# A change to a kernel

A Trainium2 kernel in Tile. Each change is traced through the code before it is run; then its result is given, and at the end why.

## The inputs

From the reference program:

~~~python
D_MODEL = 1024
BATCH = 1
SEQ = 256
DEPTH = 1
MLA_HEADS = 8
MLA_NOPE = 64
MLA_ROPE = 32
MLA_V = 64
MLA_QK = MLA_NOPE + MLA_ROPE
MLA_Q_RANK = 256
MLA_KV_RANK = 128
RET_HEADS = 4
RET_DK = 64
RET_DV = 128
CHUNK = 128
Q_BLOCK = 128
D_FF = 4 * D_MODEL
ROPE_BASE = 10000.0
EPS = 1e-5
MLA_WIDTH = MLA_HEADS * MLA_V
RET_WIDTH = RET_HEADS * RET_DV
MIX_WIDTH = MLA_WIDTH + RET_WIDTH
ALPHA = (2.0 * DEPTH) ** 0.25
BETA = (8.0 * DEPTH) ** -0.25
IN_SPLITS = (MLA_Q_RANK, MLA_KV_RANK, MLA_ROPE,
             RET_HEADS * RET_DK, RET_HEADS * RET_DK, RET_WIDTH, RET_WIDTH)
IN_WIDTH = sum(IN_SPLITS)
IN_OFFSETS = tuple(int(v) for v in np.cumsum(IN_SPLITS)[:-1])
N_META = 16
DN_HEADS = 4
DN_HEAD_DIM = 128
DN_WIDTH = DN_HEADS * DN_HEAD_DIM
DN_CONV = 4
DN_CHUNK = 64
SB_HEADS = 8
SB_HEAD_DIM = 64
SB_WIDTH = SB_HEADS * SB_HEAD_DIM
SB_BLOCK = 128
N_BRANCH = 2
IN_COLS = 4 * DN_WIDTH + 2 * DN_HEADS + 3 * SB_WIDTH + N_BRANCH * D_MODEL
COL_DN_V0 = 2 * DN_WIDTH
def setup_inputs(seed=0):
    out = dict(first_inputs(seed))
    for name, value in second_inputs(seed + 1).items():
        if name != "x":
            out[name + "_2"] = value
    return out
def setup_inputs(seed=0):
    import zlib
    import numpy as np
    out = dict(_drawn_inputs(seed))
    spreads = {}
    factors = {'b_ada': 5.507,
     'mla_q_norm': 8.0,
     'w_uq': 5.159,
     'mla_kv_norm': 8.0,
     'ret_gn_g': 8.0,
     'ret_gn_b': 33.669,
     'ln2_b': 2.765,
     'meta_tokens_2': 4.302,
     'b_gate_2': 8.0,
     'dn_a_log_2': 4.862,
     'dn_norm_g_2': 8.0,
     'ln1_b_2': 2.687,
     'router_group_b_2': 28.537,
     'router_expert_b_2': 32.023,
     'ln2_b_2': 2.852}
    for name, (base, spread) in spreads.items():
        noise = np.random.default_rng([zlib.crc32(name.encode()), seed]).standard_normal(out[name].shape)
        drawn = base * np.exp(spread * noise) if base else spread * noise
        out[name] = __import__('jax').numpy.asarray(drawn.astype(out[name].dtype))
    for name, factor in factors.items():
        out[name] = (out[name] * factor).astype(out[name].dtype)
    return out
~~~

## The kernel

This version passes the check below. Parts that the changes do not touch are left out, as marked.

~~~python
import math
from functools import partial
from itertools import chain, cycle
from contextlib import ExitStack, nullcontext
import numpy as np
import concourse.bass as bass
from concourse import mybir
F32 = mybir.dt.float32
F32R = mybir.dt.float32r
I32 = mybir.dt.int32
AF = mybir.ActivationFunctionType
ALU = mybir.AluOpType
AX = mybir.AxisListType
P = 128
D = 1024
KD = D // P
T = 256
META = 16
TM = T + META
NH = 8
DFF = 4096
# ... lines 22 to 28 stand in the diff
RMS_EPS = 1e-6
ALPHA = 2.0 ** 0.25
NEG = -1e30
# ... lines 32 to 42 stand in the diff
CONSTS = {}
def _pack(parts, table):
    off, out = 0, []
    for name, a in parts:
        table[name] = (off, a.shape[1])
        off += a.shape[1]
        out.append(a)
    return np.ascontiguousarray(np.concatenate(out, axis=1))
def shape_constants():
# ... lines 52 to 100 left out
    first = [
# ... lines 102 to 109 left out
    third = [
        ("strict", (r < c).astype(f)),
        ("before4", np.tile(before(4), (P, 1))), ("before8", np.tile(before(8), (P, 1))),
        ("iota", np.tile(np.arange(1, CAP + 1, dtype=f), (P, 1))),
        ("tie", np.tile(-np.arange(NR, dtype=f), (P, 1))), ("tiec", -i[:, None].astype(f)),
        ("number", (i[:, None] + STATIC).astype(f)),
    ]
    second += [(f"lev{n}", m) for n, m in enumerate(levels)]
    return eye, _pack(first, CONSTS), _pack(second, CONSTS), _pack(third, CONSTS), hm
def layout(inp):
# ... lines 120 to 138 left out
    out["cols"] = _pack(parts, COLS)
    rows = [a["ln_in_g"], a["ln_in_b"], a["ln1_g"][0], a["ln1_b"][0], a["ln2_g"][0], a["ln2_b"][0],
            a["ln_emb_g_2"], a["ln_emb_b_2"], a["ln1_g_2"][0], a["ln1_b_2"][0], a["ln2_g_2"][0], a["ln2_b_2"][0]]
    out["rows"] = np.ascontiguousarray(np.stack(rows))
# ... lines 143 to 145 left out
    for n, v in enumerate((b_ada[2], b_ada[5])):
        brow[n, 0] = v[:512]
        brow[n, 64] = v[512:]
    for i, v in enumerate((b_ada[3], b_ada[4])):
# ... lines 150 to 152 left out
    def slabs(w, kc, n):
        r, c = w.shape[0] // (kc * P), w.shape[1] // n
# ... lines 155 to 187 left out
    gu = np.concatenate([a["expert_w_gate_2"][0].reshape(NE, D, FE), a["expert_w_up_2"][0].reshape(NE, D, FE)], axis=2)
    out["w_gu"] = slabs(gu.reshape(NE * D, 2 * FE), 4, 2 * FE).reshape(NE, 2, P, 2048)
    w = a["expert_w_down_2"][0].reshape(NE, 2, P, 2, 512).transpose(0, 2, 3, 1, 4)
    out["w_down"] = np.ascontiguousarray(w.reshape(NE, P, 2048))
    out["ident"], out["const1"], out["const2"], out["const3"], out["headmask"] = shape_constants()
    return out
class Core:
    def __init__(self, tc, es, ap, out, probe=None):
        self.tc, self.nc, self.ap, self.out = tc, tc.nc, ap, out
# ... lines 197 to 202 stand in the diff
        self.kp = self.pool(es, "keep")
    def pool(self, es, name, side=None):
        return es.enter_context(self.tc.tile_pool(name=name, bufs=1, side=side, reuse_waits="tile"))
    def psum(self, **streams):
        self.streams = {n: cycle(b) for n, b in streams.items()}
    def ps(self, name, ring="D"):
        self.n += 1
        return self.pp.tile([P, 512], F32, tag=f"bank{next(self.streams[ring])}", name=f"{name}_{self.n}", bufs=1)
    def work(self, shape, name, ring=None, dt=F32):
        self.n += 1
        if ring is None:
            ring = min(r for r in self.rings if isinstance(r, int) and r >= 4 * math.prod(shape))
        sp, rings = (self.sp, self.rings) if ring in self.rings else self.lasting
        return sp.tile([P] + list(shape), dt, tag=f"ring{ring}", name=f"{name}_{self.n}", bufs=rings[ring])
    def keep(self, shape, name, bufs, dt=F32):
        self.n += 1
        return self.kp.tile([P] + list(shape), dt, tag=name, name=f"{name}_{self.n}", bufs=bufs)
    def small(self, n=8, dt=F32):
        self.n += 1
        return self.sm.tile([P, n], dt, tag=f"s{n}", name=f"s{n}_{self.n}", bufs=24 if n <= 8 else 64 // n)
    def col(self, name, i=0, n=1):
        o, _ = COLS[name]
        return self.cols[:, o + i:o + i + n]
    def const(self, name):
        o, n = CONSTS[name]
        return self.cst[:, o:o + n]
    def load_consts(self, name):
        n = self.ap[name].shape[1]
# ... lines 231 to 235 left out
    def load(self, src, kc, n):
        t = self.raw(kc * n)
        self.nc.sync.dma_start(t, src)
# ... lines 239 to 244 left out
    def piece(self, parts, t, i, size, pool):
# ... lines 246 to 249 left out
        wp, bufs = (self.wx, 1) if self.wx and self.cuts % (SPLITS + 1) == 0 else (self.wp, SPLITS)
        h, l = (wp.tile([P, 1024], F32R, tag=x, name=f"{x}_{self.n}", bufs=bufs) for x in ("hi", "lo"))
# ... lines 252 to 254 left out
        parts.append((h, l))
    def pieces(self, parts, n):
        def get(k, cols):
            at = k * n + cols.start
            h, l = parts[at // 1024]
            o = at % 1024
            c = slice(o, o + cols.stop - cols.start)
            return h[:, c], l[:, c]
        return get
    def slab(self, src, kc, n):
        return self.split(self.load(src, kc, n), kc, n)
    def mm3(self, out, sh, sl, mh, ml, first, last):
        mm = self.nc.tensor.matmul
        mm(out, sh, mh, start=first, stop=False)
# ... lines 269 to 278 stand in the diff
        nc.vector.tensor_scalar(v[:, :n], var, eps, None, op0=ALU.add)
        r = self.small()
        nc.gpsimd.tensor_tensor(r[:, :n], v[:, :n], self.mhalf[:, :n], op=ALU.pow)
        return r[:, :n]
    def stats(self, src, rows=P, out=None):
        nc = self.nc
        self.n += 1
        st = self.sm.tile([P, 2, 6], F32, tag="bn", name=f"bn_{self.n}", bufs=4)
        for i in range(2):
            nc.vector.bn_stats(st[:rows, i, :], src[:rows, i * 512:(i + 1) * 512])
        s = self.small()
        nc.vector.bn_aggr(s[:rows, 0:2], st[:rows])
        nc.vector.tensor_scalar(s[:rows, 2:3], s[:rows, 1:2], EPS, None, op0=ALU.add)
        r = s[:rows, 3:4] if out is None else out
        nc.gpsimd.tensor_tensor(r, s[:rows, 2:3], self.mhalf[:rows, 0:1], op=ALU.pow)
        return s[:rows, 0:1], r
    def norm(self, out, src, rows=P, scalar=False):
        nc = self.nc
        mean, r = self.stats(src, rows)
        if scalar:
            b = self.small()[:rows, 0:1]
            nc.vector.scalar_tensor_tensor(b, mean, -1.0, r, op0=ALU.mult, op1=ALU.mult)
            nc.scalar.activation(out[:rows], src[:rows], AF.Identity, bias=b, scale=r)
        else:
            nc.vector.tensor_scalar(out[:rows], src[:rows], mean, r, op0=ALU.subtract, op1=ALU.mult)
    def spread(self, out, src, nm):
        nc = self.nc
        v, sq = self.small(), self.work([D], "sq", 2048, dt=mybir.dt.bfloat16)
        nc.scalar.activation(sq, src, AF.Square, bias=nm, accum_out=v[:, 0:1])
        nc.vector.tensor_scalar(v[:, 1:2], v[:, 0:1], 1.0 / D, EPS, op0=ALU.mult, op1=ALU.add)
        return nc.gpsimd.tensor_tensor(out, v[:, 1:2], self.mhalf[:, 0:1], op=ALU.pow).ins
    def norm_affine(self, out, src, g, b):
        nc = self.nc
        mean, r = self.stats(src)
        nc.vector.scalar_tensor_tensor(out, src, mean, g, op0=ALU.subtract, op1=ALU.mult)
        nc.vector.scalar_tensor_tensor(out, out, r, b, op0=ALU.mult, op1=ALU.add)
    def row(self, i, name, ring=None):
        t = self.work([D], name, ring)
        self.nc.sync.dma_start(t, self.ap["rows"][i:i + 1, :].to_broadcast([P, D]))
        return t
    def setup(self):
        nc, ap = self.nc, self.ap
        self.xin = [self.work([D], "x") for t in range(2)]
        self.cols = self.cp.tile([P, ap["cols"].shape[1]], F32, name="cols")
        nc.sync.dma_start(self.cols, ap["cols"])
# ... lines 324 to 326 left out
        self.ident = self.cp.tile([P, P], F32, name="ident")
        nc.scalar.dma_start(self.ident, ap["ident"])
# ... lines 329 to 338 left out
        self.xh = [self.work([D], "xh", "xh") for t in range(2)]
        for t in range(2):
            self.norm(self.xh[t], self.xin[t])
# ... lines 342 to 348 left out
    def masks(self):
        self.nc.scalar.copy(self.identr, self.ident)
        self.nc.scalar.copy(self.amask, self.const("amask"))
# ... lines 352 to 364 left out
    def angles(self):
# ... lines 366 to 371 left out
        inv, ph = self.const("inv"), self.const("phase")
# ... lines 373 to 389 left out
    def split_act(self, hi, lo, f):
        self.nc.vector.tensor_copy(hi, f)
        return self.nc.vector.tensor_tensor(lo, f, hi.bitcast(F32), op=ALU.subtract).ins
# ... lines 393 to 399 left out
    def proj_in(self):
        nc, ap = self.nc, self.ap
        acc = [self.ps("acc", "acc") for _ in range(6)]
        self.hT = [self.keep([KD, TM], f"hT{s}", 1, dt=F32R) for s in "hl"]
        hh, hl = self.hT
        def modulated(k):
# ... lines 406 to 412 left out
            rows = self.work([256], "adarow")
            copied = nc.scalar.copy(rows, pa[:, :256]).ins
            for j in range(2):
                self.mm(pa[:, 256 + j:257 + j], rows[:, j * P:(j + 1) * P], self.sel4)
# ... lines 417 to 422 left out
            px = self.ps("xT")
            for t in range(2):
                self.transpose(px[:, t * P:(t + 1) * P], self.xh[t][:, k * P:(k + 1) * P])
# ... lines 426 to 432 left out
        for k in range(KD):
            if k < KD - 1:
                last = modulated(k + 1)
                nxt = weights(k + 1)
# ... lines 437 to 456 left out
    def first_mixers(self, qc, krp, rr, sg, res):
        nc, ap = self.nc, self.ap
        hh, hl = self.hT
# ... lines 460 to 475 left out
        sq = self.work([3, T], "sq")
        nc.scalar.activation(sq, qc[:, 0:3, :], AF.Square)
        psum = self.ps("ss", "ret")
# ... lines 479 to 522 left out
        for _ in chain(ret, ada):
            pass
        return gt1
    def mla(self, i, uq, ukv, ch, cl, kr, vt):
        nc = self.nc
        scale = 96.0 ** -0.5
# ... lines 529 to 588 left out
    def retention(self, rr, rv, sg):
# ... lines 590 to 603 left out
        for h in range(4):
            rows = slice(64 * (h % 2), 64 * (h % 2) + 64)
# ... lines 606 to 615 left out
        on = [self.work([4, P], "on", "ret") for _ in range(2)]
# ... lines 617 to 637 left out
        for i in range(2):
# ... lines 639 to 643 left out
            for j in range(2):
                h = 2 * i + j
                nc.scalar.activation(f[:, h, :], pt[:, j * T:(j + 1) * T], AF.Identity, bias=self.col("gn_b", h),
                                     scale=self.col("gn_g", h))
        nc.vector.tensor_tensor(f, f, sg, op=ALU.mult)
        self.split_act(self.mT[1][:, 0], self.mT[1][:, 1], f)
    def gate_row(self, gt, n):
# ... lines 651 to 665 left out
        rows = self.work([512], "gtrow", "ada")
        nc.vector.tensor_tensor(rows, pa, br, op=ALU.add)
        for nh in range(2):
            pg = self.ps("gtb")
            self.mm(pg, self.const("bc")[:, nh * P:(nh + 1) * P], rows)
            nc.scalar.copy(gt[:, nh * 512:(nh + 1) * 512], pg)
    def mod2(self):
# ... lines 673 to 682 left out
        rows = self.work([512], "gtrow", "ada")
        nc.vector.tensor_tensor(rows, pa, br, op=ALU.add)
        self.gain = self.row(2, "rowg")
        for i in range(2):
            pg = self.ps("gtb")
# ... lines 688 to 702 left out
    def residuals(self, row, xh, ring=None):
# ... lines 704 to 712 left out
    def out_part(self, py, mT, t, w, j, first, last, halves=(0, 1)):
# ... lines 714 to 719 left out
    def attend_out(self, gt1, res):
        nc, ap = self.nc, self.ap
        mT = [[m[:, s, k, :] for s in range(2)] for m in self.mT for k in range(4)]
        py = [[self.ps("y", "acc") for _ in range(2)] for _ in range(2)]
# ... lines 724 to 747 left out
        for _ in range(4):
# ... lines 749 to 752 left out
        for _ in gate:
# ... lines 754 to 756 left out
        self.xh = res
# ... lines 758 to 763 left out
    def feed_forward(self, gt2):
        nc, ap = self.nc, self.ap
        hh, hl = self.hT
        load = lambda i: self.load(ap["w_ff1"][i], KD, 256)
        acc = [[self.ps("ff", "acc") for _ in range(2)] for _ in range(2)]
        nf = DFF // 256
        hidden = {}
        def first(n):
# ... lines 772 to 778 left out
            sq = self.work([512], "ffs")
# ... lines 780 to 794 left out
        for i in range(nf):
            last = first(i)
            if i == 2:
                res = self.xh
# ... lines 799 to 814 left out
        def split(after=None):
# ... lines 816 to 819 left out
        hh, hl = self.hT
# ... lines 821 to 828 left out
        xh = [self.keep([D], "xh", 2) for t in range(2)]
        self.re, diag = self.rs[:, 4:6], {}
        split()
        for t in range(2):
# ... lines 833 to 842 left out
            last = self.spread(rs[:, 0:1], res[t], s[:, 2:3])
# ... lines 844 to 851 left out
        self.xh = xh
# ... lines 853 to 875 left out
        return diag, self.nc.gpsimd.tensor_tensor(diag, self.ident, r.to_broadcast([P, P]), op=ALU.mult).ins
# ... lines 877 to 884 left out
    def embed(self):
        nc, ap = self.nc, self.ap
        hh, hl = (a.bitcast(F32) for a in self.hT)
# ... lines 888 to 906 left out
    def project(self, w, out, n=slice(0, TM)):
        last = None
        for last in self.products(w, out, n):
            pass
        return last
    def products(self, w, out, n=slice(0, TM)):
        hh, hl = self.hT
# ... lines 914 to 929 left out
            pd = [self.ps("dn") for _ in range(2)]
# ... lines 931 to 994 left out
    def inverse(self, N, rows, heads, terms, ring, Y=None):
# ... lines 996 to 1035 left out
    def delta_meta(self, q):
# ... lines 1037 to 1046 left out
        sq, ss = self.work([P], "sqm"), self.small()
# ... lines 1048 to 1091 left out
    def delta_chunk(self, c, q):
# ... lines 1093 to 1104 left out
        sq, ss = self.work([4, P], "sq", "T"), self.small()
# ... lines 1106 to 1126 left out
        last = v4(pr)[:, :, P - 1]
# ... lines 1128 to 1130 left out
        nc.vector.tensor_tensor(kd, last, d, op=ALU.subtract)
# ... lines 1132 to 1151 left out
        for h in range(4):
            sq = self.work([P], "sqq", 512)
# ... lines 1154 to 1161 left out
    def delta_step(self, c, q, before):
# ... lines 1163 to 1198 left out
        sq, ms, v = self.work([4, P], "osq", "O"), self.small()[:, :4], self.small()[:, :4]
        nc.scalar.activation(sq, o, AF.Square)
        nc.vector.tensor_reduce(ms, sq, axis=AX.X, op=ALU.add)
# ... lines 1202 to 1239 left out
    def stick(self):
# ... lines 1241 to 1244 left out
        def logits(h):
            rows = slice(64 * (h % 2), 64 * (h % 2) + 64)
# ... lines 1247 to 1313 left out
        self.psum(dn="234501", D="67")
# ... lines 1315 to 1324 left out
        self.psum(dn="234", sb="501", D="67")
# ... lines 1326 to 1342 left out
        for _ in fill:
# ... lines 1344 to 1347 left out
    def gates(self, i):
        pg = self.ps("gate")
# ... lines 1350 to 1354 left out
    def branches(self):
        nc, ap = self.nc, self.ap
        src = []
# ... lines 1358 to 1386 left out
    def mix_out(self):
        nc, ap = self.nc, self.ap
        res = self.xh
        mT = self.mT
        py = [[self.ps("y", "acc") for _ in range(2)] for _ in range(2)]
# ... lines 1392 to 1398 left out
        pl = self.ps("logits", "gu")
        pl = [pl[:, 64 * t:64 * t + 36] for t in range(2)]
        def turn(t, i):
# ... lines 1402 to 1405 left out
            self.turned = nc.scalar.copy(hr[t][:, 4 * i:4 * i + 4, :], px.rearrange("p (k t) -> p k t", k=4)).ins
        def logits(t, i):
            for k in range(4 * i, 4 * i + 4):
                self.mm(pl[t], hr[t][:, k, :], self.wr[:, k, :], k == 0, k == KD - 1)
        def norm(t):
            mean, r = self.stats(res[t], out=self.rs[:, 6 + t:7 + t])
            nc.vector.tensor_scalar(res[t], res[t], mean, r, op0=ALU.subtract, op1=ALU.mult)
        between = {(1, 0, 3): [(turn, 0, 0)], (1, 1, 2): [(turn, 0, 1), (norm, 0)],
                   (1, 1, 3): [(logits, 0, 0), (logits, 0, 1), (self.choose, 0, pl[0]), (turn, 1, 0)]}
        for t in range(2):
            for nh in range(2):
                n = slice(nh * 512, (nh + 1) * 512)
                for j in range(2, 4):
                    for f, *a in between.get((t, nh, j), ()):
                        f(*a)
                    self.out_part(py[t], mT, t, ws[j - 2], j, False, j == 3, [nh])
                nc.vector.tensor_tensor(res[t][:, n], res[t][:, n], py[t][nh], op=ALU.add)
# ... lines 1423 to 1425 left out
        self.places(0)
        logits(1, 1)
        norm(1)
        return res, pl
    def router(self):
# ... lines 1431 to 1435 left out
        for i, w in enumerate((wb, self.wr)):
            nc.vector.tensor_reduce(sums[:, i, :], w.rearrange("p k n -> p n k"), axis=AX.X, op=ALU.add)
        pb = self.ps("router", "dn")
# ... lines 1439 to 1444 left out
    def route_tiles(self):
# ... lines 1446 to 1449 left out
        self.place, self.differ = two(g[:, 0:64]), g[:, 64:128]
        self.mask, self.el, self.rk = two(self.identr[:, 0:64]), self.ones[:, 0:32], f[:, 112:120]
        self.cst, self.sums = self.cst3, [self.cp.tile([P, 8], F32, name=f"sums{t}") for t in range(2)]
    def choose(self, t, pl):
# ... lines 1454 to 1456 left out
        nc.vector.scalar_tensor_tensor(lg, pl, self.rs[:, 6 + t:7 + t], self.smallrow[:, 8:44], op0=ALU.mult, op1=ALU.add)
        def rank(r, l, n):
# ... lines 1459 to 1461 left out
            tt(d, d, self.const(f"before{n}"), op=ALU.is_gt)
            red(r, m, axis=AX.X, op=ALU.add)
        rank(oh, lg[:, 0:4], 4)
        nc.vector.tensor_scalar(oh, oh, 0.0, None, op0=ALU.is_equal)
        ge = lambda a: a.rearrange("p (g e) -> p g e", g=4)
        group = oh[:, :, None].to_broadcast([P, 4, 8])
        tt(ge(self.el), ge(lg[:, 4:36]), group, op=ALU.mult)
# ... lines 1469 to 1471 left out
        return tt(ge(self.mask[:, t, :]), group, self.chosen[:, t, None, :].to_broadcast([P, 4, 8]), op=ALU.mult).ins
    def counts(self, t):
        if not t:
            self.pc = self.ps("place")
# ... lines 1476 to 1479 left out
    def places(self, t):
        self.nc.vector.scalar_tensor_tensor(self.place[:, t, :], self.pc[:, 32 * t:32 * t + 32], 1.0,
                                            self.mask[:, t, :].bitcast(F32), op0=ALU.add, op1=ALU.mult)
    def weigh(self):
# ... lines 1484 to 1507 left out
        self.pick = self.picks(self.comb, STATIC)
        nc.scalar.activation(self.small()[:, 0:1], self.comb[:, 0, 0:1], AF.Silu)
    def picks(self, comb, n):
        nc = self.nc
        w = 2 * P + 2 * n
        pick = self.work([2, 2 * P + 2 * NR], "pick", "pick", dt=F32R)[:, :, :w]
        ends = slice(0, P), slice(w - P, w)
        for t in range(2):
            nc.scalar.copy(pick[:, t, ends[1 - t]], self.ident)
            nc.scalar.activation(pick[:, t, ends[t]], self.ident, AF.Copy, scale=0.0)
        self.split_weights(pick, comb, n)
        return pick
    def split_weights(self, pick, comb, n):
        for t in range(2):
            h, l = (pick[:, t, P + n * i:P + n * i + n] for i in range(2))
            self.split_act(h, l, comb[:, t, 0:n])
    def ranking(self):
        nc = self.nc
        pm = self.ps("count")
        for t in range(2):
            self.mm(pm[:, :NE], self.onesr, self.mask[:, t, :], t == 0, t == 1)
        pc = self.ps("countc")
        for t in range(2):
            self.mm(pc[:NR, 0:2], self.mask[:, t, STATIC:], self.onesr[:, 0:2], t == 0, t == 1)
        self.key = self.work([NR], "key", 512)
        nc.vector.scalar_tensor_tensor(self.key, pm[:, STATIC:NE], float(NE), self.const("tie"), op0=ALU.mult, op1=ALU.add)
        c = self.small()
        nc.vector.tensor_copy(c[:NR, 1:2], pc[:NR, 0:1])
        nc.vector.scalar_tensor_tensor(c[:NR, 0:1], c[:NR, 1:2], float(NE), self.const("tiec")[:NR], op0=ALU.mult, op1=ALU.add)
        one = self.work([NR], "one", 512)[:NR]
        nc.vector.scalar_tensor_tensor(one, self.key[:NR], c[:NR, 0:1], self.ones[:NR, 64:64 + NR], op0=ALU.is_ge,
                                       op1=ALU.mult, accum_out=c[:NR, 2:3])
        perm = self.work([NR], "perm", 512)[:NR]
        nc.vector.tensor_scalar(perm, self.const("iota")[:NR, 0:NR], c[:NR, 2:3], None, op0=ALU.is_equal)
        self.most = self.small()
        nc.vector.tensor_reduce(self.most[:, 0:1], pm[:, :NE], axis=AX.X, op=ALU.max)
        yield
        pp = self.ps("ranked")
        self.mm(pp[0:1, 0:NR], self.const("number")[:NR], perm)
        self.mm(pp[0:1, 32:32 + NR], c[:NR, 1:2], perm)
        pt = self.ps("turned")
        for i, a in enumerate((self.place, self.comb)):
            for t in range(2):
                self.transpose(pt[:NR, (2 * i + t) * P:(2 * i + t + 1) * P], a[:, t, STATIC:])
        self.ids = self.work([NR], "ids", 512, dt=I32)
# ... lines 1553 to 1559 stand in the diff
        for i in range(4):
            self.mm(pr[:, 32 * i:32 * i + NR], turned[:, i, :], perm)
        self.ranked, comb = (self.work([2, NR], n, 512) for n in ("place", "comb"))
        for i, a in enumerate((self.ranked, comb)):
            nc.vector.tensor_copy(a, pr[:, 64 * i:64 * i + 64].rearrange("p (t n) -> p t n", t=2)[:, :, 0:NR])
        self.pick2 = self.picks(comb, NR)
        yield
    def moe(self, xh, pl):
        nc, ap = self.nc, self.ap
        hh, hl = self.hm = [self.keep([2, D], f"hT{s}", 1, dt=F32R) for s in "hl"]
        low = lambda eng, t, n: eng.tensor_tensor(hl[:, t, n], xh[t][:, n], hh[:, t, n].bitcast(F32), op=ALU.subtract)
        half = [slice(nh * 512, (nh + 1) * 512) for nh in range(2)]
        nc.scalar.copy(hh[:, 0], xh[0])
        low(nc.gpsimd, 0, slice(0, D))
        with self.tc.issue_after(self.turned):
            for n in half:
                nc.scalar.copy(hh[:, 1, n], xh[1][:, n])
        last = self.choose(1, pl[1])
# ... lines 1578 to 1588 stand in the diff
        rows = []
        for n in half:
            rows.append([self.work([512], f"row{x}", 2048) for x in "gb"])
            for r, x in enumerate(rows[-1]):
                nc.sync.dma_start(x, ap["rows"][8 + r:9 + r, n].to_broadcast([P, 512]))
        def residual(nh):
            n, (g, b) = half[nh], rows[nh]
            with self.tc.issue_after(self.turned):
# ... lines 1597 to 1603 stand in the diff
        at = lambda e: (lambda: slice(e, e + 1))
        def ranked(r):
            def get():
# ... lines 1607 to 1665 stand in the diff
                return g, [self.expert_part(ap["w_down"][e], eng) for e in before], at
            d = [self.expert_slot() for e in before]
            for nh in range(2):
                n = slice(nh * 1024, (nh + 1) * 1024)
                for a, e in zip(d, before):
                    (eng or self.nc.sync).dma_start(a[:, n], ap["w_down"][e, :, n].rearrange("o p n -> p (o n)"))
            d = [a.rearrange("p (k n) -> p k n", k=4) for a in d]
        return g, d, at
    def expert_slot(self, dt=F32):
        self.slots += 1
        at = self.slots % (EXP_SLOTS + self.raw_slots + MORE_SLOTS) - EXP_SLOTS
        if 0 <= at < self.raw_slots:
            return self.raw()
        pool, n = (self.ep, EXP_SLOTS) if at < 0 else (self.ex, MORE_SLOTS)
        return pool.tile([P, 2048], dt, tag="expert", name=f"expert_{self.slots}", bufs=n)
    def expert_part(self, src, eng=None):
# ... lines 1682 to 1705 stand in the diff
                for j in range(2):
# ... lines 1707 to 1722 stand in the diff
                pt = self.ps("PT")
                self.mm(pt[:, 0:wd], pl[0][:, s], pick[:, 0, :], True, False)
                self.mm(pt[:, 0:wd], pl[1][:, s], pick[:, 1, :], False, True)
                PT = self.work([2, P], "PT", "PT", dt=F32R)
# ... lines 1727 to 1748 stand in the diff
        a = self.work([FE], "a")
        nc.scalar.activation(a, pg[:, :FE], AF.Silu)
        nc.vector.tensor_tensor(a, pg[:, FE:], a, op=ALU.mult)
        pa = self.ps("aT")
        for j in range(2):
            self.transpose(pa[:, j * P:(j + 1) * P], a[:, j * P:(j + 1) * P])
        aT = self.work([2, P], "aT")
        self.turned = nc.vector.tensor_copy(aT, pa[:, :T].rearrange("p (j s) -> p j s", j=2)).ins
        return aT
    def down(self, aT, dn, nh):
        n = len(dn)
        py = self.ps("dn")
        for j in range(2):
            for e in range(n):
                r = slice(P // n * e, P // n * (e + 1))
                self.mm(py[r, :], aT[:, j, r], dn[e][:, 2 * nh + j, :], j == 0, j == 1)
        return py
    def weighted(self, py, w):
        nc = self.nc
        yh, yl = (self.work([512], f"y{s}", dt=F32R) for s in "hl")
        nc.scalar.mul(yh, py, w[:, 0:1])
        nc.vector.scalar_tensor_tensor(yl, py, w[:, 0:1], yh.bitcast(F32), op0=ALU.mult, op1=ALU.subtract)
        return yh, yl
    def scatter(self, PT, y, nh, acc, first, last):
        yh, yl = y
        for a in (yh, yl):
            for t in range(2):
                self.mm(acc[t][nh], PT[:, 1 - t, :], a, first and a is yh, last and a is yl)
    def add_half(self, res, acc):
        def add(nh):
            n = slice(nh * 512, (nh + 1) * 512)
            for t in range(2):
                self.nc.vector.scalar_tensor_tensor(res[t][:, n], acc[t][nh], 1.0, res[t][:, n], op0=ALU.mult, op1=ALU.add,
                                                    accum_out=self.sums[t][:, nh:nh + 1])
        return add
    def overflow(self, res):
        nc, tc, ap = self.nc, self.tc, self.ap
        cnt = self.cp.tile([P, 1], I32, name="count")
        nc.vector.tensor_copy(cnt[0:1], self.most[0:1, 0:1])
        n = nc.values_load(cnt[0:1, 0:1], min_val=0, max_val=T + CAP)
# ... lines 1789 to 1795 stand in the diff
                                    op=ALU.is_ge)
            nc.vector.tensor_reduce(had[:, STATIC:], d, axis=AX.X, op=ALU.add)
            nc.vector.tensor_scalar(had[:, STATIC:], had[:, STATIC:], TOP + 0.5, float(CAP // 2), op0=ALU.is_lt, op1=ALU.mult)
            nc.vector.tensor_scalar(had[:, STATIC:], had[:, STATIC:], float(CAP // 2), None, op0=ALU.add)
            nc.vector.tensor_tensor(place, place, had[:, None, :].to_broadcast([P, 2, NE]), op=ALU.subtract)
            for r in range(-(-(T - CAP // 2) // CAP)):
                if r:
# ... lines 1803 to 1812 stand in the diff
                        nc.vector.tensor_copy(a, tmp)
            self.last_norm(res)
# ... lines 1815 to 1823 stand in the diff
            nc.scalar.activation(sq, res[t], AF.Square, bias=s[:, 2:3], accum_out=s[:, 3:4])
        for t in range(2):
            s = self.sums[t]
            nc.vector.scalar_tensor_tensor(x[:, t, :], res[t], s[:, 2:3], g, op0=ALU.add, op1=ALU.mult)
            nc.vector.tensor_scalar(s[:, 4:5], s[:, 3:4], 1.0 / D, EPS, op0=ALU.mult, op1=ALU.add)
            nc.gpsimd.tensor_tensor(s[:, 5:6], s[:, 4:5], self.mhalf[:, 0:1], op=ALU.pow)
# ... lines 1830 to 1834 left out
    def run(self):
        with ExitStack() as es:
            self.rawp, self.raw_slots = self.pool(es, "raw"), 3
            with ExitStack() as e:
                self.wp = self.pool(e, "weight")
                with ExitStack() as e1:
                    self.wx = self.pool(e1, "weight1")
                    self.rings, self.sp = RINGS_1, self.pool(e1, "work1")
                    self.psum(acc="012345", D="67")
                    self.setup()
                    parts = self.proj_in()
                    res = self.residuals(0, self.xh)
                    next(res)
                    self.psum(mla="2345", ret="01", D="67")
                    gt1 = self.first_mixers(*parts, res)
                    self.psum(acc="0167", D="2345")
                    self.streams["dn"] = self.streams["acc"]
                    gt2 = self.attend_out(gt1, self.xh)
# ... lines 1853 to 1859 left out
                self.ep = self.pool(es, "experts", "right")
                self.psum(acc="0145", D="6723")
                self.rings, self.sp = {}, None
                self.branches()
                self.psum(acc="0145", gu="3", D="672")
                xh, pl = self.mix_out()
            self.rings, self.sp = RINGS_3, self.pool(es, "work3")
            self.ex = self.pool(es, "more")
            self.moe(xh, pl)
_INS = ["x", "positions", "cols", "rows", "small", "brow", "w_ada1", "w_gate", "w_ada2", "w_in", "w_rv", "w_uq", "w_ukv", "w_out", "w_ff1", "w_ff2",
        "meta", "w_in2", "w_ba", "w_branch", "w_out2", "w_router", "w_gu", "w_down", "ident", "const1", "const2",
        "const3", "headmask"]
def kernel(**inputs):
    import concourse.bacc as bacc
# ... lines 1874 to 1880 stand in the diff
    with tile.TileContext(nc) as tc:
        with ExitStack() as es:
            Core(tc, es, ap, out).run()
    r = run_bass_kernel_spmd(nc, [{f"in_{n}": arrays[n] for n in _INS}], core_ids=[0])
    return r.results[0]["out_0"].reshape(1, T, D)
~~~

## The check

Each version is built for the chip and then run in the instruction-level simulator with its race detector on. The run must end, and the outputs must be finite and agree with the reference within bounds. A version can fail by a data race, a semaphore race, a deadlock, NaN or inf, wrong values, a read of memory that it has not written, or a refusal by the build. The simulator fills memory that was never written with NaN and refuses most reads of bytes that still belong to an earlier tile. Tile gives a tile its slot at its first write; tiles of one tag take their slots in the order in which the code first writes them, while other ready work may be reordered; a deadlock over slots is found when the kernel is built. The race detector takes semaphore waits and drains, with what follows from them, as order. Queue order serves between TensorE's matmuls and transposes, except in the row-tile case below; on another engine it does not order a compute instruction's write after an earlier compute instruction's read, whatever the distance. It also counts as data races, when nothing orders them, two engines on one PSUM bank and 32-partition quadrant, reads included; two matmuls from different row tiles of one tiling mode into one bank and quadrant; and two Pool instructions in which different Q7 cores both read or both write the same 16 partitions, the cores being counted from each operand's start partition. A wait on an engine's compute instruction covers its earlier compute instructions. Most reads of SBUF or PSUM bytes last written under another tensor's name are refused, padding included.

## Change 1, to the kernel above

~~~diff
--- before.py
+++ after.py
@@ -22,7 +22,7 @@
 NE = 32
 FE = 256
 CAP = 64
-STATIC, TOP = 8, 4
+STATIC, TOP = 6, 2
 NR = NE - STATIC
 ZW = 2 * META + 3 * P
 EPS = 1e-5
@@ -32,11 +32,10 @@
 PI = math.pi
 IN_COLS = 5640
 RINGS_1 = {8192: 2, 6688: 1, 4096: 5, 3072: 6, 2048: 5, 1024: 6, "xh": 2, "gt": 2, "trig": 1, "ada": 3, "ret": 6}
-RINGS_3 = {4096: 3, 2048: 4, 1024: 2, "P": 2, "PT": 4, "pick": 2, 512: 16}
-EXP_SLOTS, MORE_SLOTS = 11, 3
+RINGS_3 = {8192: 2, 2048: 4, 1024: 2, "P": 2, "PT": 4, "pick": 2, "turned": 1, 512: 16}
+EXP_SLOTS, MORE_SLOTS = 11, 4
 SPLITS = 4
 FILL = 1
-GAPS = (1, 3, 5, 6, 7)
 RINGS_2 = {"T": 9, "o": 2}
 RINGS_M = {"P": 10, 6464: 1, "y": 12, "xp": 2, "O": 4, "S": 2, 512: 9, 1024: 1, 2048: 1, 4096: 3, 4352: 1, "u": 6}
 COLS = {}
@@ -197,6 +196,7 @@
         self.probe = probe or (lambda name, t: None)
         self.es = es
         self.n, self.slots, self.cuts, self.wx = 0, -1, 0, None
+        self.line = None
         self.cp = self.pool(es, "const")
         self.sm = self.pool(es, "small")
         self.pp = es.enter_context(self.tc.tile_pool(name="psum", bufs=1, space=bass.MemoryType.PSUM, reuse_waits="tile"))
@@ -269,10 +269,17 @@
         mm(out, sh, ml, start=False, stop=False)
         return mm(out, sl, mh, start=False, stop=last)
     def mm(self, out, lhsT, rhs, first=True, last=True):
-        self.nc.tensor.matmul(out, lhsT, rhs, start=first, stop=last)
+        with self.tc.issue_after(self.line) if self.line else nullcontext():
+            i = self.nc.tensor.matmul(out, lhsT, rhs, start=first, stop=last).ins
+        if self.line:
+            self.line = i
+        return i
     def transpose(self, out, src):
         n = src.partition_size()
-        self.nc.tensor.transpose(out, src, self.ident[:n, :n])
+        with self.tc.issue_after(self.line) if self.line else nullcontext():
+            i = self.nc.tensor.transpose(out, src, self.ident[:n, :n]).ins
+        if self.line:
+            self.line = i
     def rstd(self, var, eps, n=1):
         nc = self.nc
         v = self.small()
@@ -1553,7 +1560,7 @@
         nc.vector.tensor_copy(self.ids[0:1], pp[0:1, 0:NR])
         nc.vector.tensor_scalar(self.most[0:1, 1:2], pp[0:1, 32 + TOP:33 + TOP], float(CAP // 2), None, op0=ALU.add)
         nc.vector.tensor_tensor(self.most[0:1, 0:1], self.most[0:1, 0:1], self.most[0:1, 1:2], op=ALU.max)
-        turned = self.work([4, P], "turned", 2048)[:NR]
+        turned = self.work([4, P], "turned", "turned")[:NR]
         nc.vector.tensor_copy(turned, pt[:NR].rearrange("p (i t) -> p i t", i=4))
         yield
         pr = self.ps("ranked")
@@ -1578,11 +1585,11 @@
         self.counts(1)
         with self.tc.issue_after(last):
             low(nc.vector, 1, half[0])
-        first = []
+        passes, first = self.passes(), []
         for t in range(2):
             if t:
                 self.places(t)
-            first.append(self.select(self.place[:, t, 0:4], CAP))
+            first.append(self.select(passes[:2], t))
         with self.tc.issue_after(last):
             low(nc.vector, 1, half[1])
         acc = [[self.ps("moe", "acc") for _ in range(2)] for _ in range(2)]
@@ -1597,7 +1604,9 @@
                 for x in xh:
                     nc.vector.scalar_tensor_tensor(x[:, n], x[:, n], ALPHA, g, op0=ALU.mult, op1=ALU.mult)
                     nc.vector.scalar_tensor_tensor(x[:, n], b, ALPHA, x[:, n], op0=ALU.mult, op1=ALU.add)
-        self.experts(self.passes(), self.groups(), acc, self.add_half(xh, acc), first, self.ranking(), residual)
+        self.ordered = True
+        self.experts(passes, acc, self.add_half(xh, acc), first, self.ranking(), residual)
+        self.ordered, self.line = False, None
         self.last_norm(xh)
         self.overflow(xh)
     def passes(self):
@@ -1607,59 +1616,58 @@
                 n = self.nc.values_load(self.ids[0:1, r:r + 1], engines=[mybir.EngineType.SP], min_val=STATIC, max_val=NE - 1)
                 return bass.ds(n, 1)
             return get
-        static = [[at(e) for e in range(2 * p, 2 * p + 2)] for p in range(STATIC // 2)]
-        top = [[ranked(r) for r in range(2 * p, 2 * p + 2)] for p in range(TOP // 2)]
-        return static + top + [[ranked(r) for r in range(p, p + 4)] for p in range(TOP, NR, 4)]
-    def groups(self):
-        static = [(lambda t, e=e: self.place[:, t, e:e + 4], CAP, lambda: self.pick, STATIC, e) for e in range(0, STATIC, 4)]
-        rest = [(r, min(4, TOP - r), CAP) for r in range(0, TOP, 4)]
-        rest += [(r, min(8, NR - r), CAP // 2) for r in range(TOP, NR, 8)]
-        return static + [(lambda t, r=r, n=n: self.ranked[:, t, r:r + n], w, lambda: self.pick2, NR, r) for r, n, w in rest]
-    def experts(self, passes, groups, acc, done, first=None, ranking=None, residual=None, eng=None):
+        static = [([at(e), at(e + 1)], lambda t, e=e: self.place[:, t, e:e + 2], CAP, lambda: self.pick, STATIC, e)
+                  for e in range(0, STATIC, 2)]
+        def some(r, n):
+            return [ranked(i) for i in range(r, r + n)], lambda t: self.ranked[:, t, r:r + n], P // n, lambda: self.pick2, NR, r
+        top = [some(r, 2) for r in range(0, TOP, 2)]
+        rest = [some(r, 4) for r in range(TOP, NR, 4)]
+        return static + rest[:-1] + top + rest[-1:]
+    def experts(self, passes, acc, done, first=None, ranking=None, residual=None, eng=None):
         n = len(passes)
         x, pg, at = [], {}, {}
-        gathers = self.gathers(groups, x, first)
-        for _ in range(3):
-            next(gathers, None)
+        gathers = self.gathers(passes, x, first)
+        g = lambda: next(gathers, None)
+        for _ in range(4):
+            g()
+        r = (lambda: next(ranking, None)) if ranking else (lambda: None)
         y = {}
-        def down(p, nh):
-            return self.down(aT, dn, nh), x[p][2]
+        aT = dn = None
+        def down(p, dn):
+            for nh in range(2):
+                y[p, nh] = self.weighted(self.down(aT, dn, nh), x[p][2])
         def scatter(p, nh):
             self.scatter(x[p][1], y.pop((p, nh)), nh, acc, p == 0, p == n - 1)
         for p in range(n):
-            w, dn, at[p] = self.expert_weights(passes[p], at.get(p - 1), eng)
+            w, dn, at[p] = self.expert_weights(passes[p][0], at.get(p - 1), eng)
+            if p == 0:
+                between = {1: [g], 3: [r], 5: [self.weigh, r] if ranking else [], 7: [g, g]}
+                after = []
+            elif p == 1:
+                between = {1: [r, g], 5: [g, g], 7: [partial(residual, 0), partial(residual, 1)] if residual else []}
+                after = [g, g]
+            else:
+                between = {3: [g, g] if p % 2 else []}
+                after = [g, g] if p % 2 else [g, g, g]
+            pg[p] = self.gate_up(x[p][0], w, between)
             if p:
-                aT = self.hidden(pg.pop(p - 1))
-            g = lambda: next(gathers, None)
-            if ranking and p == 0:
-                r = lambda: next(ranking, None)
-                others = [g, g, r, self.weigh, r]
-            elif ranking and p == 1:
-                others = [g, partial(residual, 0), g, partial(residual, 1), g, g, g, g, r]
-            else:
-                others = [g] * (2 if p and p % 2 == 0 else 4)
-            if p > 1:
-                others += [partial(scatter, p - 2, nh) for nh in range(2)]
-            pg[p] = self.gate_up(x[p][0], w, others)
-            for f in others:
+                down(p - 1, dn)
+            aT = self.hidden(pg.pop(p))
+            for f in after:
                 f()
             if p:
                 for nh in range(2):
-                    y[p - 1, nh] = self.weighted(*down(p - 1, nh))
+                    scatter(p - 1, nh)
         p = n - 1
         _, dn, _ = self.expert_weights(None, at[p], eng)
-        aT = self.hidden(pg.pop(p))
-        for nh in range(2):
-            py = down(p, nh)
-            scatter(p - 1, nh)
-            y[p, nh] = self.weighted(*py)
+        down(p, dn)
         for nh in range(2):
             scatter(p, nh)
             done(nh)
     def expert_weights(self, experts, before, eng=None):
         ap, g, d, at = self.ap, None, None, None
         if experts is not None:
-            at = [f() for f in experts]
+            at = [get() for get in experts]
             g = [[self.expert_part(ap["w_gu"][e, i], eng) for e in at] for i in range(2)]
         if before is not None:
             if experts is not None:
@@ -1682,24 +1690,25 @@
         t = self.expert_slot()
         (eng or self.nc.sync).dma_start(t, src.rearrange("o p n -> p (o n)"))
         return t.rearrange("p (k n) -> p k n", k=4)
-    def select(self, place, width):
-        n = place.shape[1]
-        p = self.work([T], "P", "P", dt=F32R)[:, :n * width]
-        self.nc.vector.tensor_tensor(p.rearrange("p (e s) -> p e s", e=n),
-                                     self.const("iota")[:, None, :width].to_broadcast([P, n, width]),
-                                     place[:, :, None].to_broadcast([P, n, width]), op=ALU.is_equal)
+    def select(self, passes, t):
+        p = self.work([T], "P", "P", dt=F32R)
+        for i, (_, place, width, *_) in enumerate(passes):
+            n = P // width
+            self.nc.vector.tensor_tensor(p[:, i * P:(i + 1) * P].rearrange("p (e s) -> p e s", e=n),
+                                         self.const("iota")[:, None, :width].to_broadcast([P, n, width]),
+                                         place(t)[:, :, None].to_broadcast([P, n, width]), op=ALU.is_equal)
         return p
-    def gathers(self, groups, out, first=None):
+    def gathers(self, passes, out, first=None):
         nc = self.nc
         hh, hl = self.hm
-        places = lambda g: [self.select(g[0](t), g[1]) for t in range(2)]
-        nxt = first or places(groups[0])
-        yield
-        for q, (place, width, picked, np_, c0) in enumerate(groups):
-            pl = nxt
-            cols = pl[0].shape[1]
-            xT = [self.work([KD, P], "xT") for _ in range(cols // P)]
-            x = [[t] for t in xT]
+        groups = [passes[i:i + 2] for i in range(0, len(passes), 2)]
+        places = lambda g: [self.select(g, t) for t in range(2)]
+        for q, group in enumerate(groups):
+            pl = first if first and q == 0 else places(group)
+            yield
+            cols = P * len(group)
+            xT = self.work([KD, T], "xT")
+            x = [[xT[:, :, i * P:(i + 1) * P]] for i in range(len(group))]
             out += x
             for i in range(4):
                 px = self.ps("xT")
@@ -1707,16 +1716,15 @@
                     k = 2 * i + j
                     o = px[:, j * T:j * T + cols]
                     for t in range(2):
-                        self.mm(o, hh[:, t, k * P:(k + 1) * P], pl[t], t == 0, False)
-                        self.mm(o, hl[:, t, k * P:(k + 1) * P], pl[t], False, t == 1)
+                        self.mm(o, hh[:, t, k * P:(k + 1) * P], pl[t][:, :cols], t == 0, False)
+                        self.mm(o, hl[:, t, k * P:(k + 1) * P], pl[t][:, :cols], False, t == 1)
                     g, b = self.col("ln1_g2", k), self.col("ln1_b2", k)
-                    for s, a in enumerate(xT):
-                        if (s + j) % 2 if len(xT) == 1 else s:
-                            nc.vector.tensor_scalar(a[:, k, :], o[:, s * P:(s + 1) * P], g, b, op0=ALU.mult, op1=ALU.add)
-                        else:
-                            nc.scalar.activation(a[:, k, :], o[:, s * P:(s + 1) * P], AF.Identity, bias=b, scale=g)
+                    if j:
+                        nc.vector.tensor_scalar(xT[:, k, :cols], o, g, b, op0=ALU.mult, op1=ALU.add)
+                    else:
+                        nc.scalar.activation(xT[:, k, :cols], o, AF.Identity, bias=b, scale=g)
                 yield
-            for i in range(len(xT)):
+            for i, (_, _, width, picked, np_, c0) in enumerate(group):
                 s = slice(i * P, (i + 1) * P)
                 pick = picked()
                 wd = 2 * P + 2 * np_
@@ -1727,22 +1735,22 @@
                 nc.vector.tensor_copy(PT, pt[:, 0:2 * (P + 2 * np_)].rearrange("p (t n) -> p t n", t=2)[:, :, 0:P])
                 w = self.small()
                 for e in range(P // width):
-                    r, c = slice(width * e, width * (e + 1)), P + c0 + i * (P // width) + e
+                    r, c = slice(width * e, width * (e + 1)), P + c0 + e
                     nc.vector.tensor_copy(w[r, 1:2], pt[r, c + np_:c + np_ + 1])
                     nc.vector.tensor_tensor(w[r, 0:1], w[r, 1:2], pt[r, c:c + 1], op=ALU.add)
                 x[i] += [PT, w]
-                if i == len(xT) - 1 and q < len(groups) - 1:
-                    nxt = places(groups[q + 1])
                 yield
-    def gate_up(self, xT, gu, others):
+    def gate_up(self, xT, gu, between):
         n = len(gu[0])
         pg = self.ps("gu", "gu")
         for k in range(KD):
             for e in range(n):
                 r = slice(P // n * e, P // n * (e + 1))
-                self.mm(pg[r, :], xT[:, k, r], gu[k // 4][e][:, k % 4, :], k == 0, k == KD - 1)
-            if others and k in GAPS:
-                others.pop(0)()
+                i = self.mm(pg[r, :], xT[:, k, r], gu[k // 4][e][:, k % 4, :], k == 0, k == KD - 1)
+                if self.ordered and not self.line:
+                    self.line = i
+            for f in between.get(k, ()):
+                f()
         return pg
     def hidden(self, pg):
         nc = self.nc
@@ -1789,7 +1797,7 @@
         with tc.If(n > CAP):
             place, tmp = (self.work([2, NE], f"ov{i}") for i in range(2))
             nc.vector.tensor_copy(place, self.place)
-            d = self.work([NR, NR], "d", 4096)
+            d = self.work([NR, NR], "d", 8192)
             had = self.small(32)
             nc.vector.memset(had, float(CAP))
             nc.vector.tensor_tensor(d, self.key[:, None, :].to_broadcast([P, NR, NR]), self.key[:, :, None].to_broadcast([P, NR, NR]),
@@ -1803,10 +1811,10 @@
                     nc.vector.tensor_scalar(place, place, -float(CAP), None, op0=ALU.add)
                 with tc.For_i(0, NE // 4) as p:
                     acc = [[self.ps("ov", "acc") for _ in range(2)] for _ in range(2)]
-                    passes = [[lambda e=2 * i + j: bass.ds(4 * p + e, 1) for j in range(2)] for i in range(2)]
+                    passes = [([lambda e=2 * i + j: bass.ds(4 * p + e, 1) for j in range(2)],
+                               lambda t, e=2 * i: place[:, t, e:e + 2], CAP, lambda: self.pick, STATIC, 2 * i) for i in range(2)]
                     self.split_weights(self.pick, self.comb, STATIC)
-                    self.experts(passes, [(lambda t: place[:, t, 0:4], CAP, lambda: self.pick, STATIC, 0)], acc,
-                                 self.add_half(res, acc), eng=nc.gpsimd)
+                    self.experts(passes, acc, self.add_half(res, acc), eng=nc.gpsimd)
                     for a in (place, self.comb):
                         nc.vector.tensor_copy(tmp[:, :, :NE - 4], a[:, :, 4:])
                         nc.vector.tensor_copy(tmp[:, :, NE - 4:], a[:, :, :4])
@@ -1815,9 +1823,12 @@
     def last_norm(self, res):
         nc = self.nc
         x = self.expert_slot().rearrange("p (t n) -> p t n", t=2)
-        g, b = self.row(10, "rowg", 4096), self.row(11, "rowb", 4096)
+        gb = self.expert_slot().rearrange("p (t n) -> p t n", t=2)
+        for i in range(2):
+            nc.sync.dma_start(gb[:, i], self.ap["rows"][10 + i:11 + i, :].to_broadcast([P, D]))
+        g, b = gb[:, 0], gb[:, 1]
         halves = [slice(nh * 512, (nh + 1) * 512) for nh in range(2)]
-        sq = self.work([D], "sq", 4096)
+        sq = self.expert_slot()[:, :D]
         for t in range(2):
             s = self.sums[t]
             nc.vector.tensor_scalar(s[:, 2:3], s[:, 0:1], s[:, 1:2], -1.0 / D, op0=ALU.add, op1=ALU.mult)
@@ -1874,7 +1885,7 @@
     import concourse.tile as tile
     from concourse.bass_utils import run_bass_kernel_spmd
     arrays = layout(inputs)
-    nc = bacc.Bacc("TRN2", target_bir_lowering=False, num_devices=1)
+    nc = bacc.Bacc("TRN2", target_bir_lowering=False, num_devices=1, dynamic_dma_scratch_size=1024)
     ap = {n: nc.dram_tensor(f"in_{n}", arrays[n].shape, mybir.dt.from_np(arrays[n].dtype), kind="ExternalInput").ap()
           for n in _INS}
     out = nc.dram_tensor("out_0", (T, D), F32, kind="ExternalOutput").ap()
~~~

### Trace

1. The hunks in order.
 - `STATIC, TOP = 6, 2`: `NR` becomes 26.
 - `RINGS_3`: the 4096 ring goes; 8192:2 and "turned":1 come. `MORE_SLOTS` becomes 4 and `GAPS` goes.
 - `self.line`: a chain of `issue_after` edges in `mm` and `transpose`.
 - `turned` moves to its own tag.
 - `moe`: `select(passes[:2], t)`, and `self.ordered` around `experts`.
 - `passes` carries the place, width, pick and column of each pass; `groups` goes.
 - `experts` is rescheduled; `select`, `gathers` and `gate_up` are rewritten. xT is one [8, 256] tile per pair of passes.
 - `overflow`: `d` in ring 8192, new pass tuples.
 - `last_norm`: rows and `sq` in expert slots.
 - `dynamic_dma_scratch_size=1024`.

2. Pass list. Static starts at e = 0, 2, 4 (3 passes). `range(TOP, NR, 4)` is 2, 6, 10, 14, 18, 22 (6 passes), the last ending at 26 = NR. Top is one pass, r = 0, n = 2. The order is 3 static, 5 rest, 1 top, 1 rest: 10 passes, 5 full pairs. Experts are 6 + 2 + 24 = 32, each once. Widths are 64 for two experts and 32 for four, so `n * width` is always 128.

3. Do NR = 26 and STATIC = 6 fit the fixed offsets? `pr[:, 32*i:32*i+NR]` and `pp[0:1, 32:32+NR]` need NR ≤ 32, which holds. In `gathers`, wd is 256 + 12 = 268 or 256 + 52 = 308, within a 512-column bank. The PT copy takes columns 0:128 and (P + 2np_):(P + 2np_ + 128), that is 140:268 or 180:308, all written. Weight columns are P + c0 + e and that plus np_; the largest, 128 + 25 + 26 = 179, lies before the second block at 180. `ones[:NR, 64:64+NR]` reaches column 90; the tile's width is left out. Transposes of `a[:, t, STATIC:]` give 26 rows, read as `pt[:NR]`.

4. Generator count: per pair one yield after the selects, four after px, two after PT, so 7. Before p = 0, `g` runs 4 times: selects, i = 0, 1, 2, which fill k = 0..5. In `gate_up(0)`, i = 3 runs after k = 1 and fills k = 6, 7 before they are read. `r` at 3 is ranking stage one. At 5 `self.weigh` makes `comb` and `pick`, then stage two reads `comb`. At 7 `g, g` makes PT0 and PT1, which need `self.pick`: present. That is 7 calls, pair 0 complete.

5. p = 1: `[r, g]` at k = 1. Stage three writes `ranked` and `pick2`; then the selects for pair 1 (static 4, rest 2) read `self.ranked`. The order inside the list closes that question. `g, g` at 5 and `after = [g, g]` give all four px steps. `gate_up(2)` therefore finds xT complete. p = 2: after = PT2, PT3, selects of pair 2. p = 3: two px steps at k = 3 and two after. The pattern repeats: p = 4, 6 finish a pair, p = 5, 7 gather the next, p = 8 makes PT8 and PT9, and its third `g` gets None. `down(p - 1)` always finds `x[p-1][2]`.

6. Ranked ids: p = 3 is the first pass with `ranked(r)`. Its `values_load` of `ids` follows stage two at p = 0. `number` starts at STATIC, matching `min_val=STATIC`.

7. Could the TensorE chain close a cycle over slots? Every edge goes backwards in code, so a cycle needs a first write whose slot is freed only by later code.
 - xT, 2 slots: pair 2 first writes in `gate_up(3)`; pair 0 was last read in `gate_up(1)`. Pair 3 at p = 5 needs reads of p = 2, 3.
 - "P", 2 slots: `places(g)` runs after the old pair's last PT matmul.
 - "PT", 4 slots: PT4 and PT5 at p = 4 take the slots of PT0 and PT1, scattered at p = 1 and 2.
 - 2048, 4 slots: the four `row` tiles are read by `residual` at k = 7 of p = 1, before `down(0)` makes the first y tiles. Had `turned` stayed here its matmuls would have preceded `residual`; its own tag removes that. Later, y of p - 1 is scattered before the next `down`.
 - 1024, 2 slots: `a`, `aT` alternate; `down(p-1)` stands before `hidden(p)`. No cycle on the printed lines.

8. Banks. "gu" has the single bank 3: pg(p - 1) is consumed by `hidden(p-1)` before `gate_up(p)`. `acc` holds 0, 1, 4, 5. The D ring 6, 7, 2 serves px, ranking, PT, aT and dn; each tile's readers stand in the same step as its writers, and by step 7 the slots they need are not held by later code, so the chain does not trap one. ScalarE reads px half 0 and VectorE half 1 of one bank, which the Trainium skill's PSUM page names a collision when simultaneous; Tile orders same-bank pairs of two engines within a tensor. Pair (top, rest) changes nothing here.

9. `self.ordered` is set before `experts` in `moe` and False afterwards, so `gate_up` in `overflow` finds the attribute and `self.line` stays None; no edge crosses into the If or loop. `with A if B else nullcontext()` parses, and `nullcontext` is imported.

10. Expert slots: 11 + 3 + 4 = 18 rotate. A four-expert pass takes 8 gate and at most 4 down tiles, 12. `last_norm` takes three: x, `gb` (2 × 1024 floats, both halves loaded before g and b are read) and `sq[:, :D]`, written by ScalarE. All have a writer under their own name before a read.

11. `overflow`: `d` is 26 × 26 × 4 = 2704 bytes in the 8192 ring. Its two passes take place columns 0:2 and 2:4, with c0 = 0 and 2; `split_weights` fills columns 0..5. Rotation by 4 over 8 trips covers 32 experts. With n = 2, `g` totals 4 + 1 + 2 = 7 by p = 0; p = 1 needs none. `residual` None gives an empty list, `ranking` None a no-op. `scatter(0)` starts, `scatter(1)` stops. `most` tests rank TOP plus 32 against CAP, consistent with TOP = 2.

12. Space. Ring growth: 16384 + 2048 - 12288 = 6144; pick, two slots of 2464 against 2432, adds 64; one more expert slot adds 8192. The sum is 14400 bytes per partition. The scratch falls from 16 KiB, which the Trainium skill's SBUF page gives as the carveout, to 1024: 15360 bytes gained. The net is 960 bytes less used.

13. Is 1024 bytes enough for the `eng=nc.gpsimd` loads? By the DMA page's swizzle, a 128-partition transfer gives 8 data descriptors and one completion per engine. At 16 bytes a descriptor, 9 take 144 bytes. A ring of that size can hold several such DMAs, though the exact ring rule is not stated, and Pool DMAs in lines left out cannot be counted. This stays a small risk.

14. Remaining risk: a left-out line, such as one in `weigh`, that names ring 4096. Both printed users in this phase that name it, `d` and `last_norm`, were moved. The riskiest new access is the read of xT k = 6, 7 in `gate_up(0)`, closed by `1: [g]`; next is `self.ranked` in the selects, closed by `[r, g]`. No fault was found, so the version is expected to pass.

Verdict before the run: it passes the check (chance of passing: 83 in 100).

### Result

The version passed the check.

## Why change 1 passed

A near version deadlocked:

~~~text
DeadlockException: Deadlock detected!
Tile turned_975_6460 (needed by I-6461, InstTensorCopy from kernel.py::1564) is waiting for a slot of tag 'ring2048' of pool 'work3' (bufs=4); all of that tag's slots are held by rowb_950_6329, rowb_952_6333, rowg_949_6328, rowg_951_6332.
Tile aT_983_6489 (needed by I-6490, InstMatmult from kernel.py::280) is waiting for a slot of tag 'bank6' of pool 'psum' (bufs=1); all of that tag's slots are held by turned_973_6451.
[cut]
~~~

From that version to this one:

~~~diff
--- before.py
+++ after.py
@@ -33,5 +33,5 @@
 IN_COLS = 5640
 RINGS_1 = {8192: 2, 6688: 1, 4096: 5, 3072: 6, 2048: 5, 1024: 6, "xh": 2, "gt": 2, "trig": 1, "ada": 3, "ret": 6}
-RINGS_3 = {8192: 2, 2048: 4, 1024: 2, "P": 2, "PT": 4, "pick": 2, 512: 16}
+RINGS_3 = {8192: 2, 2048: 4, 1024: 2, "P": 2, "PT": 4, "pick": 2, "turned": 1, 512: 16}
 EXP_SLOTS, MORE_SLOTS = 11, 4
 SPLITS = 4
@@ -1561,5 +1561,5 @@
         nc.vector.tensor_scalar(self.most[0:1, 1:2], pp[0:1, 32 + TOP:33 + TOP], float(CAP // 2), None, op0=ALU.add)
         nc.vector.tensor_tensor(self.most[0:1, 0:1], self.most[0:1, 0:1], self.most[0:1, 1:2], op=ALU.max)
-        turned = self.work([4, P], "turned", 2048)[:NR]
+        turned = self.work([4, P], "turned", "turned")[:NR]
         nc.vector.tensor_copy(turned, pt[:NR].rearrange("p (i t) -> p i t", i=4))
         yield
~~~

The easiest place to break is the wait of `residual` behind a slot. Its four row tiles of 2048 bytes fill `2048: 4`. They are freed only by `residual`, at `7:` of p = 1, under `issue_after(self.turned)`. By then `self.turned` is the aT copy of `hidden` for p = 0.

In the near version, stage two of `ranking` at p = 0 wanted a slot of the same ring for `turned`. The message names the holders: `rowg_949_6328`, `rowb_950_6329`, `rowg_951_6332`, `rowb_952_6333`. The copy I-6461 could not run, so the PSUM tile `turned_973_6451` kept `bank6`. I-6490, a transpose into `aT_983_6489`, waited for that bank. The likely closing edge, in the cut part of the message, is `residual` waiting for the copy of that aT.

The line `"turned": 1` and the call `self.work([4, P], "turned", "turned")[:NR]` give the copy a slot that no row tile holds. It has one user, so it waits for nothing. The rule comes from the message and the code: a tile's first write must not need a slot whose release is ordered behind that write. The later y tiles still use ring 2048, but `down(p - 1, dn)` comes after `residual`.

The trace in hindsight. Step 7 decided it: it picked out ring 2048, its four `row` tiles and the separate tag. Step 7 is incomplete: it names the later matmuls on `turned`, while the message shows the copy I-6461 blocking `bank6`, and the edge `issue_after(self.turned)` on `residual` was not followed. Recounted: 10 passes, 7 generator calls per pair, 18 expert slots, and 14400 bytes added against 15360 freed, 960 net.

Step 3 left the width of `ones` open, step 14 the unseen users of ring 4096, and step 13 guessed at the 1024-byte scratch. The pass settles these for the build and, on the paths that ran, for the simulator; whether the small scratch suffices on a chip is not run.

To carry over. When TensorE work is chained in code order and a later reader is placed with `issue_after`, check each ring whose slots that reader alone frees: any earlier tile of the tag can block a PSUM bank, and through it the instruction that the reader waits for.
